# A change to a kernel

A Trainium2 kernel in raw Bass for eight cores. Each change is traced through the code before it is run; then its result is given, and at the end why.

## The inputs

From the reference program:

~~~python
D_MODEL = 1024
BATCH = 4
SEQ = 4096
DEPTH = 1
CTX_LEN = 256
GRID_W = 64
HEAD_DIM = 128
N_HEADS_GDN = 4
N_HEADS_RET = 4
W_GDN = N_HEADS_GDN * HEAD_DIM
W_RET = N_HEADS_RET * HEAD_DIM
MIX_WIDTH = W_GDN + W_RET
IN_COLS = 4 * W_GDN + 4 * N_HEADS_GDN + 4 * W_RET
CONV_K = 5
CHUNK = 64
D_FF = ((8 * D_MODEL + 3 * 256 - 1) // (3 * 256)) * 256
ROPE_THETA = 10000.0
ROPE_SEQ_PAIRS = 16
ROPE_ROW_PAIRS = 24
ROPE_COL_PAIRS = 24
HALF = HEAD_DIM // 2
NORM_EPS = 1e-6
def setup_inputs(seed: int = 0) -> dict:
    key = jax.random.key(seed)
    ks = jax.random.split(key, 19)
    f32 = jnp.float32
    def nrm(k, shape, scale):
        return scale * jax.random.normal(k, shape, f32)
    x = nrm(ks[0], (BATCH, SEQ, D_MODEL), 1.0)
    c = nrm(ks[1], (BATCH, D_MODEL), 1.0)
    ctx = nrm(ks[2], (BATCH, CTX_LEN, D_MODEL), 1.0)
    c_ctx = nrm(ks[3], (D_MODEL,), 1.0)
    ada_w = nrm(ks[4], (DEPTH, D_MODEL, 6 * D_MODEL), D_MODEL ** -0.5)
    ada_b = nrm(ks[5], (DEPTH, 6 * D_MODEL), 0.02)
    norm_mix_g = 1.0 + nrm(ks[6], (DEPTH, D_MODEL), 0.05)
    norm_ffn_g = 1.0 + nrm(ks[7], (DEPTH, D_MODEL), 0.05)
    w_in = nrm(ks[8], (DEPTH, D_MODEL, IN_COLS), D_MODEL ** -0.5)
    conv_w = nrm(ks[9], (DEPTH, CONV_K, 3 * W_GDN), CONV_K ** -0.5)
    gdn_a_log = jnp.log(jax.random.uniform(ks[10], (DEPTH, 2, N_HEADS_GDN), f32, 1.0, 16.0))
    dt = jnp.exp(jax.random.uniform(ks[11], (DEPTH, 2, N_HEADS_GDN), f32, math.log(1e-3), math.log(1e-1)))
    gdn_dt_bias = dt + jnp.log(-jnp.expm1(-dt))
    gdn_norm_g = 1.0 + nrm(ks[12], (DEPTH, HEAD_DIM), 0.05)
    heads = jnp.arange(N_HEADS_RET, dtype=f32)
    ret_decay_logit = jnp.log(2.0 ** (5.0 + heads) - 1.0) + nrm(ks[13], (DEPTH, 2, N_HEADS_RET), 0.01)
    ret_norm_g = 1.0 + nrm(ks[14], (DEPTH, HEAD_DIM), 0.05)
    w_out = nrm(ks[15], (DEPTH, MIX_WIDTH, D_MODEL), MIX_WIDTH ** -0.5)
    w_ffn_in = nrm(ks[16], (DEPTH, D_MODEL, 2 * D_FF), D_MODEL ** -0.5)
    w_ffn_out = nrm(ks[17], (DEPTH, D_FF, D_MODEL), D_FF ** -0.5)
    final_g = 1.0 + nrm(ks[18], (D_MODEL,), 0.05)
    return {"x": x, "c": c, "ctx": ctx, "c_ctx": c_ctx, "ada_w": ada_w, "ada_b": ada_b,
            "norm_mix_g": norm_mix_g, "norm_ffn_g": norm_ffn_g, "w_in": w_in, "conv_w": conv_w,
            "gdn_a_log": gdn_a_log, "gdn_dt_bias": gdn_dt_bias, "gdn_norm_g": gdn_norm_g,
            "ret_decay_logit": ret_decay_logit, "ret_norm_g": ret_norm_g, "w_out": w_out,
            "w_ffn_in": w_ffn_in, "w_ffn_out": w_ffn_out, "final_g": final_g}
~~~

## The kernel

This version passes the check below. Parts that the changes do not touch are left out, as marked.

~~~python
import contextlib
import numpy as np
import concourse.bass as bass
import concourse.mybir as mybir
from concourse.bass_utils import run_bass_kernel_spmd
F32 = mybir.dt.float32
BF16 = mybir.dt.bfloat16
U8 = mybir.dt.uint8
AF = mybir.ActivationFunctionType
ALU = mybir.AluOpType
CTX, LAT, DM, HD, C = 256, 4096, 1024, 128, 128
T = CTX + LAT
NCH = T // C
OWN0, OWN1 = 2, 18
NOWN = 16
DFF = 2816
EPS = 1e-6
QS = float(HD) ** -0.5
CB_I, CB_MI, CB_MS, CB_LM, CB_DIST, CB_ONES, NCB = 0, 1, 3, 5, 19, 21, 22
RO_GN, RO_RN, RO_AL, RO_DTB, RO_RL, NRS = 0, 128, 256, 264, 272, 280
RO_FG, RO_B1, RO_B2, NRO = 280, 1304, 2328, 3352
class Signal:
    counting = True
    def __init__(self, sem):
        self.sem = sem
        self.n = 0
        self.value = {}
    def up(self, *keys, by=1):
        self.n += by
        if Signal.counting:
            for k in keys:
                self.value[k] = self.n
        return self.sem, by
    def dma(self, *keys):
        return self.up(*keys, by=16)
    def at(self, *key):
        k = key[0] if len(key) == 1 else key
        if Signal.counting:
            return self.sem, 1
        return self.sem, self.value[k]
class Nothing:
    def then_inc(self, sem, by):
        return self
class Engine:
    def __init__(self, real):
        self.real = real
        self.had = {}
    def wait_ge(self, sem, value):
        if self.real is None or self.had.get(sem.num, 0) >= value:
            return
        self.had[sem.num] = value
        self.real.wait_ge(sem, value)
    def matmul(self, out, lhsT, rhs, start=True, stop=True):
        return self.real.matmul(out, lhsT, rhs, start=start, stop=stop) if self.real else Nothing()
    def transpose(self, out, in_, ident):
        return self.real.transpose(out, in_, ident) if self.real else Nothing()
    def activation(self, out, in_, func, **kw):
        return self.real.activation(out, in_, func, **kw) if self.real else Nothing()
    def copy(self, out, in_):
        return self.real.copy(out, in_) if self.real else Nothing()
    def tensor_copy(self, out, in_):
        return self.real.tensor_copy(out, in_) if self.real else Nothing()
    def tensor_tensor(self, out, a, b, op):
        return self.real.tensor_tensor(out, a, b, op) if self.real else Nothing()
    def tensor_scalar(self, out, a, s1, s2, op0, op1=None):
        if not self.real:
            return Nothing()
        if op1 is None:
            return self.real.tensor_scalar(out, a, s1, None, op0)
        return self.real.tensor_scalar(out, a, s1, s2, op0, op1)
    def scalar_tensor_tensor(self, out, a, s, b, op0, op1):
        return self.real.scalar_tensor_tensor(out, a, s, b, op0, op1) if self.real else Nothing()
    def copy_predicated(self, out, mask, data):
        return self.real.copy_predicated(out, mask, data) if self.real else Nothing()
    def memset(self, out, v):
        return self.real.memset(out, v) if self.real else Nothing()
    def dma_start(self, out, in_):
        return self.real.dma_start(out=out, in_=in_) if self.real else Nothing()
    def drain(self):
        return self.real.drain() if self.real else Nothing()
def interleave(gens):
    gens = list(gens)
    while gens:
        nxt = []
        for g in gens:
            try:
                yield next(g)
                nxt.append(g)
            except StopIteration:
                pass
        gens = nxt
def chain(gs):
    for g in gs:
        yield from g
def delayed(g, n):
    for _ in range(n):
        yield None
    yield from g
def prep_steps(g):
    for k in ("kp", "dec", "nA", "init"):
        yield (k, g, 0)
    for l in range(2, 8):
        yield ("X", g, l)
        yield ("ED", g, l)
def scan_steps(g, j):
    yield ("pk", g, j)
    yield ("pv", g, j)
    if g["full"]:
        yield ("pq", g, j)
    yield ("S", g, j)
def gdn_groups():
    fg = [(0, c0, [0, 1]) for c0 in [0] + list(range(OWN0, OWN1, 2))]
    rg = [(1, c0, [1, 0]) for c0 in [0] + list(range(NCH - 2, OWN0 - 1, -2))]
    out = []
    i = k = 0
    while i < len(fg) or k < len(rg):
        if k < len(rg):
            out.append(rg[k]); k += 1
        if i < len(fg) and k * len(fg) >= i * len(rg):
            out.append(fg[i]); i += 1
    last = {}
    groups = []
    for n, (d, c0, order) in enumerate(out):
        groups.append(dict(n=n, d=d, c0=c0, order=order, t=n % 4, s=n % 8, full=OWN0 <= c0 < OWN1))
    for g in groups:
        g["before"] = []
        for j in g["order"]:
            g["before"].append(last.get(g["d"]))
            last[g["d"]] = g["c0"] + j
    return groups
def gdn_schedule(groups):
    out = []
    prev = []
    for w0 in range(0, len(groups) + 4, 4):
        wave = groups[w0:w0 + 4]
        gens = [delayed(prep_steps(g), i) for i, g in enumerate(wave)]
        for d in range(2):
            sc = [scan_steps(g, j) for g in prev if g["d"] == d for j in range(2)]
            if sc:
                gens.append(chain(sc))
        out += [s for s in interleave(gens) if s is not None]
        prev = wave
    return out
def ret_schedule():
    def step(d, c):
        if OWN0 <= c < OWN1:
            yield ("qk", d, c)
        yield ("S", d, c)
    def batch():
        yield ("kz", 1, 0)
        yield ("batch", 1, 0)
# ... lines 152 to 154 left out
def build():
    nc = bass.Bass("TRN2", target_bir_lowering=False)
    def IN(name, shape):
        return nc.dram_tensor(name, list(shape), F32, kind="ExternalInput").ap()
# ... lines 159 to 164 left out
    out = nc.dram_tensor("out", [2048, DM], F32, kind="ExternalOutput").ap()
    adv = ada_w.rearrange("(k p) n -> p k n", p=128)
    wv = w_in.rearrange("(k p) n -> p k n", p=128)
    wov = w_out.rearrange("(k p) n -> p k n", p=128)
    wfov = w_fo.rearrange("(k p) n -> p k n", p=128)
    wfiv = w_fi.rearrange("(k p) n -> p k n", p=128)
    top = contextlib.ExitStack()
    def sig(name):
        return Signal(top.enter_context(nc.semaphore(name)))
    def SB(stack, name, shape, dt):
        return stack.enter_context(nc.sbuf_tensor(name, list(shape), dt))
    with top:
        banks = [top.enter_context(nc.psum_tensor("bank%d" % i, [128, 512], F32)) for i in range(8)]
        def bank16(i):
            return banks[i][:, :].bitcast(BF16)
# ... lines 180 to 184 left out
        idb = SB(top, "idb", [128, 128], BF16)
        def cb(i):
            i = i - 14 if i >= CB_DIST else i
            return cstf[:, i * 128:(i + 1) * 128]
        ones_f = cb(CB_ONES)
        MI = [cb(CB_MI), cb(CB_MI + 1)]; MS = [cb(CB_MS), cb(CB_MS + 1)]; DIST = [cb(CB_DIST), cb(CB_DIST + 1)]
        def LM8(d, l):
            return lm8[:, d * 7 + (l - 1), :, :]
        modT = SB(top, "modT", [128, 48, 2], F32)
        g1row = SB(top, "g1row", [128, DM], BF16); g2row = SB(top, "g2row", [128, DM], BF16)
        sc1 = SB(top, "sc1", [128, 8, 4], F32)
        sc2 = SB(top, "sc2", [128, 8, 2], F32)
# ... lines 197 to 206 left out
        yT = SB(top, "yT", [128, 8, 2048], BF16)
# ... lines 208 to 235 left out
        W_ = 256
        def bfv(base, k):
            return base[:, k * W_:(k + 1) * W_].rearrange("p (g x) -> p g x", x=128)
        def f32v(base, k):
            return base[:, k * W_:(k + 2) * W_].bitcast(F32).rearrange("p (g x) -> p g x", x=128)
# ... lines 241 to 267 left out
        wo = SB(top, "wo", [128, 8, DM], BF16)
        fgrow = SB(top, "fgrow", [128, DM], F32)
        wfo = SB(top, "wfo", [128, 22, DM], BF16)
        wst = [SB(top, "wst%d" % i, [128, 8, 512], BF16) for i in range(2)]
        x1 = SB(top, "x1", [128, 4, DM], F32)
        h2T = SB(top, "h2T", [128, 8, 512], BF16)
        aT = SB(top, "aT", [128, 22, 512], BF16)
        xob = [SB(top, "xob%d" % i, [128, DM], F32) for i in range(2)]
        fsq = [SB(top, "fsq%d" % i, [128, DM], BF16) for i in range(2)]
        fss = [SB(top, "fss%d" % i, [128, 4], F32) for i in range(2)]
        fxn = [SB(top, "fxn%d" % i, [128, DM], BF16) for i in range(2)]
        sg = [SB(top, "sg%d" % i, [128, 4, 512], BF16) for i in range(2)]
        ob = [SB(top, "ob%d" % i, [128, DM], F32) for i in range(2)]
        d_cst = sig("d_cst"); d_lmf = sig("d_lmf"); const = sig("const"); stage = sig("stage")
        d_cv = sig("d_cv"); d_bias = sig("d_bias"); d_adw = [sig("d_adw%d" % i) for i in range(2)]
        scv_ok = sig("scv_ok"); scb_ok = sig("scb_ok"); ada = sig("ada"); grow = sig("grow"); mod = sig("mod")
        d_xt = [sig("d_xt%d" % i) for i in range(2)]
# ... lines 285 to 298 left out
        d_row = sig("d_row"); d_ob = [sig("d_ob%d" % i) for i in range(2)]; wo_dve = sig("wo_dve"); wo_pool = sig("wo_pool")
        d_xo = [sig("d_xo%d" % i) for i in range(2)]; x1p = sig("x1p"); x1_ok = sig("x1_ok"); f_rstd = sig("f_rstd"); f_xn = sig("f_xn")
        f_tr = sig("f_tr"); f_ha = sig("f_ha"); f_hd = sig("f_hd"); d_wst = [sig("d_wst%d" % i) for i in range(2)]
        ffp = sig("ffp"); f_sg = sig("f_sg"); f_aT = sig("f_aT"); wfo_ok = sig("wfo_ok"); fop = sig("fop"); x2 = sig("x2")
        o_rstd = sig("o_rstd"); o_ok = sig("o_ok"); d_out = [sig("d_out%d" % i) for i in range(2)]
# ... lines 304 to 310 left out
        def bc(ap2d, n=2):
            return ap2d.unsqueeze(1).to_broadcast([128, n, 128])
        def fl(ap):
            return ap.rearrange("p g x -> p (g x)")
        def end_of(e, k):
            e.drain().then_inc(*stage.up((k, e.real is None)))
            e.wait_ge(stage.sem, 4 * k)
        def sp_program(sp):
# ... lines 319 to 338 left out
            sp.wait_ge(stage.sem, 4 * 3)
            sp.dma_start(fgrow[:], rowc[:, RO_FG:RO_FG + DM]).then_inc(*d_row.dma("fg"))
            for k in range(8):
                if k >= 2:
                    sp.wait_ge(*(wo_dve if k % 2 else wo_pool).at(k - 2))
                sp.dma_start(ob[k % 2][:], wov[:, k, :]).then_inc(*d_ob[k % 2].dma(("wo", k)))
            for grp in range(4):
                for bb in range(4):
                    blk = grp * 4 + bb
                    if blk >= 2:
                        sp.wait_ge(*x1_ok.at(blk - 2, 1))
                    sp.dma_start(xob[blk % 2][:], xo[blk * 128:(blk + 1) * 128, :]).then_inc(*d_xo[blk % 2].dma(blk))
                if grp == 0:
                    for j in range(22):
                        if j >= 2:
                            sp.wait_ge(*wfo_ok.at(j - 2))
                        else:
                            sp.wait_ge(*(wo_dve if j else wo_pool).at(6 + j))
                        sp.dma_start(ob[j % 2][:], wfov[:, j, :]).then_inc(*d_ob[j % 2].dma(("wfo", j)))
                for bb in range(4):
                    blk = grp * 4 + bb
                    sp.wait_ge(*o_ok.at(blk))
                    sp.dma_start(out[blk * 128:(blk + 1) * 128, :], ob[blk % 2][:]).then_inc(*d_out[blk % 2].dma(blk))
            sp.wait_ge(*d_out[0].at(14))
            sp.wait_ge(*d_out[1].at(15))
        def pe_program(pe):
            pe.wait_ge(*scv_ok.at("scv"))
# ... lines 366 to 535 left out
        def pe_ret(pe, h):
# ... lines 537 to 609 left out
            for oc in own:
                pe.wait_ge(*on_pool.at(h, oc))
                if oc >= 2:
                    pe.wait_ge(*y_ok.at(h, oc - 2))
                pe.transpose(bank16(6 + oc % 2)[:, 0:128], ysc[oc % 2][:], idb[:]).then_inc(*on_pe.up((h, oc)))
            pe.wait_ge(*y_ok.at(h, 15))
        def pe_ffn(pe):
            pe.wait_ge(*wo_dve.at(7))
            pe.wait_ge(*wo_pool.at(6))
            nst = 0
            for grp in range(4):
                for bb in range(4):
                    blk = grp * 4 + bb
                    for hf in range(2):
                        if blk >= 1:
                            pe.wait_ge(*x1_ok.at(blk - 1, hf))
                        if grp >= 1:
                            pe.wait_ge(*x2.at(blk - 1 if bb == 0 else grp * 4 - 1, 1))
                        for k in range(8):
                            m = pe.matmul(banks[hf][:, :], yT[:, k, blk * 128:(blk + 1) * 128], wo[:, k, hf * 512:(hf + 1) * 512], k == 0, k == 7)
                        m.then_inc(*x1p.up((blk, hf)))
                    pe.wait_ge(*f_xn.at(blk))
                    if blk >= 1:
                        pe.wait_ge(*f_ha.at(blk - 1))
                        pe.wait_ge(*f_hd.at(blk - 1))
                    for k in range(8):
                        m = pe.transpose(bank16(2 + k // 4)[:, (k % 4) * 128:(k % 4 + 1) * 128], fxn[blk % 2][:, k * 128:(k + 1) * 128], idb[:])
                    m.then_inc(*f_tr.up(blk))
                pe.wait_ge(*f_ha.at(grp * 4 + 3))
                pe.wait_ge(*f_hd.at(grp * 4 + 3))
                for j0 in range(0, 22, 4):
                    nj = min(4, 22 - j0)
                    pe.wait_ge(*d_wst[nst % 2].at(nst))
                    for jj in range(nj):
                        j = j0 + jj
                        if j >= 2:
                            pe.wait_ge(*f_sg.at(grp, j - 2))
                        elif grp >= 1:
                            pe.wait_ge(*f_sg.at(grp - 1, 20 + j))
                        for k in range(8):
                            m = pe.matmul(banks[4 + j % 2][:, :], wst[nst % 2][:, k, jj * 128:(jj + 1) * 128], h2T[:, k, :], k == 0, k == 7)
                        m.then_inc(*ffp.up((grp, "g", j), ("wst", nst)))
                    nst += 1
                    pe.wait_ge(*d_wst[nst % 2].at(nst))
                    for jj in range(nj):
                        j = j0 + jj
                        if j >= 2:
                            pe.wait_ge(*f_aT.at(grp, j - 2))
                        elif grp >= 1:
                            pe.wait_ge(*f_aT.at(grp - 1, 20 + j))
                        for k in range(8):
                            m = pe.matmul(banks[6 + j % 2][:, :], wst[nst % 2][:, k, jj * 128:(jj + 1) * 128], h2T[:, k, :], k == 0, k == 7)
                        m.then_inc(*ffp.up((grp, "u", j), ("wst", nst)))
                    nst += 1
                pe.wait_ge(*f_aT.at(grp, 21))
                pe.wait_ge(*wfo_ok.at(21))
                for bb in range(4):
                    blk = grp * 4 + bb
                    for hf in range(2):
                        if bb >= 1:
                            pe.wait_ge(*x2.at(blk - 1, hf))
                        for j in range(22):
                            m = pe.matmul(banks[hf][:, :], aT[:, j, bb * 128:(bb + 1) * 128], wfo[:, j, hf * 512:(hf + 1) * 512], j == 0, j == 21)
                        m.then_inc(*fop.up((blk, hf)))
        def act_program(act):
            act.wait_ge(*d_cv.at("cv"))
# ... lines 676 to 807 left out
        def act_ret(act, h):
# ... lines 809 to 863 left out
            for oc in own:
                act.wait_ge(*on_pe.at(h, oc))
                act.copy(yT[:, h, oc * 128:(oc + 1) * 128], bank16(6 + oc % 2)[:, 0:128]).then_inc(*y_ok.up((h, oc)))
        def act_ffn(act):
            for grp in range(4):
                for bb in range(4):
                    blk = grp * 4 + bb
                    i = blk % 2
                    act.wait_ge(*x1_ok.at(blk, 1))
                    if blk >= 2:
                        act.wait_ge(*f_xn.at(blk - 2))
                    if grp >= 1:
                        act.wait_ge(*o_ok.at(grp * 4 - 1))
                    act.activation(fsq[i][:], x1[:, bb, :], AF.Square, accum_out=fss[i][:, 0:1]).then_inc(*f_rstd.up(("sq", blk)))
                    act.wait_ge(*f_rstd.at("sq", blk))
                    act.activation(fss[i][:, 1:2], fss[i][:, 0:1], AF.Ln, bias=EPS, scale=1.0 / DM).then_inc(*f_rstd.up(("ln", blk)))
                    act.wait_ge(*f_rstd.at("ln", blk))
                    act.activation(fss[i][:, 2:3], fss[i][:, 1:2], AF.Exp, scale=-0.5).then_inc(*f_rstd.up(("rs", blk)))
                    act.wait_ge(*f_tr.at(blk))
                    for k in range(4):
                        m = act.activation(h2T[:, k, bb * 128:(bb + 1) * 128], bank16(2)[:, k * 128:(k + 1) * 128], AF.Identity,
                                           bias=sc2[:, k, 1:2], scale=sc2[:, k, 0:1])
                    m.then_inc(*f_ha.up(blk))
                for j in range(22):
                    act.wait_ge(*ffp.at(grp, "g", j))
                    if j >= 8:
                        act.wait_ge(*f_aT.at(grp, j - 8))
                    act.activation(sg[(j // 4) % 2][:, j % 4, :], banks[4 + j % 2][:, :], AF.Silu).then_inc(*f_sg.up((grp, j)))
                for bb in range(4):
                    blk = grp * 4 + bb
                    i = blk % 2
                    act.wait_ge(*x2.at(blk, 1))
                    if blk >= 2:
                        act.wait_ge(*o_ok.at(blk - 2))
                    act.activation(fsq[i][:], x1[:, bb, :], AF.Square, accum_out=fss[i][:, 0:1]).then_inc(*o_rstd.up(("sq", blk)))
                    act.wait_ge(*o_rstd.at("sq", blk))
                    act.activation(fss[i][:, 1:2], fss[i][:, 0:1], AF.Ln, bias=EPS, scale=1.0 / DM).then_inc(*o_rstd.up(("ln", blk)))
                    act.wait_ge(*o_rstd.at("ln", blk))
                    act.activation(fss[i][:, 2:3], fss[i][:, 1:2], AF.Exp, scale=-0.5).then_inc(*o_rstd.up(("rs", blk)))
        def dve_program(dve):
# ... lines 904 to 907 left out
            dve.tensor_copy(idb[:], cstf[:, 0:128]).then_inc(*const.up("idb"))
# ... lines 909 to 923 left out
            dve.tensor_copy(sc2[:, :, 1], modT[:, 24:32, 0]).then_inc(*mod.up("sc2"))
# ... lines 925 to 1058 left out
        def dve_rope(dve, i, bank, c0, G):
            pv3 = bank[:, 0:G * 128].rearrange("p (g x) -> p g x", x=128)
            t1 = pv3[:, :, 0:64]; t2 = pv3[:, :, 64:128]
            cosv = cs_sb[:, c0:c0 + G, 0:64]; sinv = cs_sb[:, c0:c0 + G, 64:128]
            dve.tensor_tensor(rts[i][:, 0, 0:G, :], t1, cosv, ALU.mult)
            dve.tensor_tensor(rts[i][:, 1, 0:G, :], t2, sinv, ALU.mult)
            dve.tensor_tensor(rts[i][:, 2, 0:G, :], t1, sinv, ALU.mult)
            return dve.tensor_tensor(rts[i][:, 3, 0:G, :], t2, cosv, ALU.mult)
# ... lines 1067 to 1134 left out
        def dve_ffn(dve):
            for k in range(1, 8, 2):
                dve.wait_ge(*d_ob[1].at("wo", k))
                dve.tensor_tensor(wo[:, k, :], ob[1][:], g1row[:], ALU.mult).then_inc(*wo_dve.up(k))
            for grp in range(4):
                for bb in range(4):
                    blk = grp * 4 + bb
                    i = blk % 2
                    dve.wait_ge(*d_xo[i].at(blk))
                    if grp >= 1:
                        dve.wait_ge(*o_ok.at(grp * 4 - 1))
                    for hf in range(2):
                        dve.wait_ge(*x1p.at(blk, hf))
                        dve.tensor_tensor(x1[:, bb, hf * 512:(hf + 1) * 512], banks[hf][:, :], xob[i][:, hf * 512:(hf + 1) * 512], ALU.add).then_inc(*x1_ok.up((blk, hf)))
                    dve.wait_ge(*f_rstd.at("rs", blk))
                    if blk >= 2:
                        dve.wait_ge(*f_tr.at(blk - 2))
                    dve.tensor_scalar(fxn[i][:], x1[:, bb, :], fss[i][:, 2:3], None, ALU.mult).then_inc(*f_xn.up(blk))
                    dve.wait_ge(*f_tr.at(blk))
                    for k in range(4, 8):
                        m = dve.tensor_scalar(h2T[:, k, bb * 128:(bb + 1) * 128], bank16(3)[:, (k - 4) * 128:(k - 3) * 128],
                                              sc2[:, k, 0:1], sc2[:, k, 1:2], ALU.mult, ALU.add)
                    m.then_inc(*f_hd.up(blk))
                for j in range(22):
                    dve.wait_ge(*ffp.at(grp, "u", j))
                    dve.wait_ge(*f_sg.at(grp, j))
                    if grp >= 1:
                        dve.wait_ge(*fop.at(grp * 4 - 1, 1))
                    dve.tensor_tensor(aT[:, j, :], banks[6 + j % 2][:, :], sg[(j // 4) % 2][:, j % 4, :], ALU.mult).then_inc(*f_aT.up((grp, j)))
                    if grp == 0:
                        dve.wait_ge(*d_ob[j % 2].at("wfo", j))
                        dve.tensor_tensor(wfo[:, j, :], ob[j % 2][:], g2row[:], ALU.mult).then_inc(*wfo_ok.up(j))
                for bb in range(4):
                    blk = grp * 4 + bb
                    i = blk % 2
                    for hf in range(2):
                        dve.wait_ge(*fop.at(blk, hf))
                        dve.wait_ge(*f_xn.at(grp * 4 + 3))
                        dve.tensor_tensor(x1[:, bb, hf * 512:(hf + 1) * 512], banks[hf][:, :], x1[:, bb, hf * 512:(hf + 1) * 512], ALU.add).then_inc(*x2.up((blk, hf)))
                    dve.wait_ge(*o_rstd.at("rs", blk))
                    if blk >= 2:
                        dve.wait_ge(*d_out[i].at(blk - 2))
                    else:
                        dve.wait_ge(*wfo_ok.at(21))
                    dve.wait_ge(*d_row.at("fg"))
                    dve.scalar_tensor_tensor(ob[i][:], x1[:, bb, :], fss[i][:, 2:3], fgrow[:], ALU.mult, ALU.mult).then_inc(*o_ok.up(blk))
        def pool_program(pool):
            end_of(pool, 1)
            pool.dma_start(wab[:], w_ab.rearrange("(k p) n -> p k n", p=128)).then_inc(*d_wab.dma("wab"))
            for h in range(4):
                for w, col in (("k", 512 + h * 128), ("v", 1024 + h * 128), ("q", h * 128), ("z", 1536 + h * 128)):
                    if w == "k" and h > 0:
                        pool.wait_ge(*zp.at(h - 1, 15))
                    elif w == "v":
                        pool.wait_ge(*proj.at(h, "k", 8))
                    elif w == "q":
                        pool.wait_ge(*proj.at(h, "v", 8))
                    elif w == "z":
                        pool.wait_ge(*proj.at(h, "q", 4))
                    pool.dma_start(wq[:], wv[:, :, col:col + 128]).then_inc(*d_wq.dma((h, w)))
                pool.wait_ge(*q_ok.at(h))
                if h > 0:
                    pool.wait_ge(*y_ok.at(h - 1, 15))
                for d in range(2):
                    pool.memset(Sf[d][:], 0.0)
                    pool.memset(Sb[d][:], 0.0)
                pool.memset(oacc[:], 0.0).then_inc(*zero.up(h))
                pool.wait_ge(*zero.at(h))
                pool_waves(pool, h)
                for oc in own:
                    pool.wait_ge(*on_dve.at(h, oc))
                    if oc >= 2:
                        pool.wait_ge(*on_pe.at(h, oc - 2))
                    else:
                        pool.wait_ge(*z_ok.at(h, 15))
                    pool.tensor_tensor(ysc[oc % 2][:], junk[:, 128 + (oc % 2) * 128:256 + (oc % 2) * 128], zs[:, oc, :], ALU.mult).then_inc(*on_pool.up((h, oc)))
            end_of(pool, 2)
            for c0, G in kgroups:
                m = pool.dma_start(cs_sb[:, c0:c0 + G, :], cs[:, c0:c0 + G, :])
                m.then_inc(*d_cs.dma("all"))
            for h in range(4, 8):
                pool_ret(pool, h)
            end_of(pool, 3)
            pool_ffn(pool)
# ... lines 1219 to 1251 left out
        def pool_first(h, c):
            return order_of[c] == 0
# ... lines 1254 to 1307 left out
        def pool_ffn(pool):
            for k in range(0, 8, 2):
                pool.wait_ge(*d_ob[0].at("wo", k))
                pool.tensor_tensor(wo[:, k, :], ob[0][:], g1row[:], ALU.mult).then_inc(*wo_pool.up(k))
            nst = 0
            for grp in range(4):
                for j0 in range(0, 22, 4):
                    nj = min(4, 22 - j0)
                    for half in range(2):
                        if nst >= 2:
                            pool.wait_ge(*ffp.at("wst", nst - 2))
                        pool.dma_start(wst[nst % 2][:, :, 0:nj * 128], wfiv[:, :, half * DFF + j0 * 128:half * DFF + (j0 + nj) * 128]).then_inc(*d_wst[nst % 2].dma(nst))
                        nst += 1
        programs = dict(sync=sp_program, tensor=pe_program, scalar=act_program, vector=dve_program, gpsimd=pool_program)
        signals = [s for s in locals().values() if isinstance(s, Signal)]
        signals += [s for ring in (d_adw, d_xt, d_rw, d_ob, d_xo, d_wst, d_out) for s in ring]
# ... lines 1324 to 1336 left out
def _flipseq(a):
    return np.concatenate([a[:CTX][::-1], a[CTX:][::-1]], axis=0)
def _rope_tables():
    rows = LAT // 64
    row = np.repeat(np.arange(rows, dtype=np.float32), 64)
    col = np.tile(np.arange(64, dtype=np.float32), rows)
# ... lines 1343 to 1345 left out
    def aa(pos, n):
        inv = (np.float32(10000.0) ** (-np.arange(n, dtype=np.float32) / np.float32(n))).astype(np.float32)
        return pos[:, None] * inv[None, :]
# ... lines 1349 to 1450 left out
~~~

## The check

Each version is built for the chip and then run in the instruction-level simulator with its race detector on. The run must end, and the outputs must be finite and agree with the reference within bounds. A version can fail by a data race, a semaphore race, a deadlock, NaN or inf, wrong values, a read of memory that it has not written, or a refusal by the build. The simulator fills memory that was never written with NaN and refuses most reads of bytes that still belong to an earlier tile.

## Change 1, to the kernel above

~~~diff
--- before.py
+++ after.py
@@ -268,16 +268,16 @@
         wo = SB(top, "wo", [128, 8, DM], BF16)
         fgrow = SB(top, "fgrow", [128, DM], F32)
         wfo = SB(top, "wfo", [128, 22, DM], BF16)
-        wst = [SB(top, "wst%d" % i, [128, 8, 512], BF16) for i in range(2)]
-        x1 = SB(top, "x1", [128, 4, DM], F32)
-        h2T = SB(top, "h2T", [128, 8, 512], BF16)
+        wst = [SB(top, "wst%d" % i, [128, 8, 2, 256], BF16) for i in range(3)]
+        x1 = [SB(top, "x1%d" % i, [128, 4, DM], F32) for i in range(2)]
         aT = SB(top, "aT", [128, 22, 512], BF16)
-        xob = [SB(top, "xob%d" % i, [128, DM], F32) for i in range(2)]
-        fsq = [SB(top, "fsq%d" % i, [128, DM], BF16) for i in range(2)]
-        fss = [SB(top, "fss%d" % i, [128, 4], F32) for i in range(2)]
+        fsq = SB(top, "fsq", [128, DM], BF16)
+        fss = [SB(top, "fss%d" % i, [128, 4], F32) for i in range(2)]; oss2 = [SB(top, "oss2%d" % i, [128, 4], F32) for i in range(2)]
         fxn = [SB(top, "fxn%d" % i, [128, DM], BF16) for i in range(2)]
-        sg = [SB(top, "sg%d" % i, [128, 4, 512], BF16) for i in range(2)]
+        sg = [SB(top, "sg%d" % i, [128, 512], BF16) for i in range(3)]
         ob = [SB(top, "ob%d" % i, [128, DM], F32) for i in range(2)]
+        wstage = [x1[1][:, i, :] for i in range(3)]
+        wstage += [aT[:, 4 * i:4 * i + 4, :].rearrange("p a x -> p (a x)").bitcast(F32) for i in range(5)]
         d_cst = sig("d_cst"); d_lmf = sig("d_lmf"); const = sig("const"); stage = sig("stage")
         d_cv = sig("d_cv"); d_bias = sig("d_bias"); d_adw = [sig("d_adw%d" % i) for i in range(2)]
         scv_ok = sig("scv_ok"); scb_ok = sig("scb_ok"); ada = sig("ada"); grow = sig("grow"); mod = sig("mod")
@@ -296,10 +296,10 @@
         r_k = sig("r_k"); r_v = sig("r_v"); r_q = sig("r_q"); r_z = sig("r_z"); r_rot = sig("r_rot"); r_kt = sig("r_kt"); r_qt = sig("r_qt")
         r_ktp = sig("r_ktp"); r_qtp = sig("r_qtp"); r_kT = sig("r_kT"); r_vt = sig("r_vt"); r_qT = sig("r_qT"); r_zs = sig("r_zs")
         rc_act = sig("rc_act"); rc_dve = sig("rc_dve"); kz = sig("kz"); kzp = sig("kzp")
-        d_row = sig("d_row"); d_ob = [sig("d_ob%d" % i) for i in range(2)]; wo_dve = sig("wo_dve"); wo_pool = sig("wo_pool")
-        d_xo = [sig("d_xo%d" % i) for i in range(2)]; x1p = sig("x1p"); x1_ok = sig("x1_ok"); f_rstd = sig("f_rstd"); f_xn = sig("f_xn")
-        f_tr = sig("f_tr"); f_ha = sig("f_ha"); f_hd = sig("f_hd"); d_wst = [sig("d_wst%d" % i) for i in range(2)]
-        ffp = sig("ffp"); f_sg = sig("f_sg"); f_aT = sig("f_aT"); wfo_ok = sig("wfo_ok"); fop = sig("fop"); x2 = sig("x2")
+        d_row = sig("d_row"); d_wo = sig("d_wo"); d_ob = [sig("d_ob%d" % i) for i in range(2)]; wo_dve = sig("wo_dve"); wo_pool = sig("wo_pool")
+        d_x1 = [sig("d_x1%d" % i) for i in range(4)]; x1p = sig("x1p"); x1_ok = sig("x1_ok"); f_rstd = sig("f_rstd"); f_xn = sig("f_xn")
+        f_tr = sig("f_tr"); f_ha = sig("f_ha"); f_hd = sig("f_hd"); d_wst = [sig("d_wst%d" % i) for i in range(3)]
+        ffg = sig("ffg"); ffu = sig("ffu"); f_sg = sig("f_sg"); f_aT = sig("f_aT"); wfo_ok = sig("wfo_ok"); fop = sig("fop"); x2 = sig("x2")
         o_rstd = sig("o_rstd"); o_ok = sig("o_ok"); d_out = [sig("d_out%d" % i) for i in range(2)]
         groups = gdn_groups()
         waves = gdn_schedule(groups)
@@ -339,26 +339,23 @@
             sp.wait_ge(stage.sem, 4 * 3)
             sp.dma_start(fgrow[:], rowc[:, RO_FG:RO_FG + DM]).then_inc(*d_row.dma("fg"))
             for k in range(8):
-                if k >= 2:
-                    sp.wait_ge(*(wo_dve if k % 2 else wo_pool).at(k - 2))
-                sp.dma_start(ob[k % 2][:], wov[:, k, :]).then_inc(*d_ob[k % 2].dma(("wo", k)))
-            for grp in range(4):
-                for bb in range(4):
-                    blk = grp * 4 + bb
-                    if blk >= 2:
-                        sp.wait_ge(*x1_ok.at(blk - 2, 1))
-                    sp.dma_start(xob[blk % 2][:], xo[blk * 128:(blk + 1) * 128, :]).then_inc(*d_xo[blk % 2].dma(blk))
-                if grp == 0:
-                    for j in range(22):
-                        if j >= 2:
-                            sp.wait_ge(*wfo_ok.at(j - 2))
-                        else:
-                            sp.wait_ge(*(wo_dve if j else wo_pool).at(6 + j))
-                        sp.dma_start(ob[j % 2][:], wfov[:, j, :]).then_inc(*d_ob[j % 2].dma(("wfo", j)))
-                for bb in range(4):
-                    blk = grp * 4 + bb
-                    sp.wait_ge(*o_ok.at(blk))
-                    sp.dma_start(out[blk * 128:(blk + 1) * 128, :], ob[blk % 2][:]).then_inc(*d_out[blk % 2].dma(blk))
+                sp.dma_start(wstage[k], wov[:, k, :]).then_inc(*d_wo.dma(k))
+            for bb in range(4):
+                sp.dma_start(x1[0][:, bb, :], xo[bb * 128:(bb + 1) * 128, :]).then_inc(*d_x1[bb].dma(bb))
+            for j in range(2):
+                sp.dma_start(ob[j][:], wfov[:, j, :]).then_inc(*d_ob[j].dma(("wfo", j)))
+            sp.wait_ge(*wo_dve.at("staged"))
+            sp.wait_ge(*wo_pool.at("staged"))
+            for bb in range(4):
+                sp.dma_start(x1[1][:, bb, :], xo[(4 + bb) * 128:(5 + bb) * 128, :]).then_inc(*d_x1[bb].dma(4 + bb))
+            for j in range(2, 22):
+                sp.wait_ge(*wfo_ok.at(j - 2))
+                sp.dma_start(ob[j % 2][:], wfov[:, j, :]).then_inc(*d_ob[j % 2].dma(("wfo", j)))
+            for blk in range(16):
+                sp.wait_ge(*o_ok.at(blk))
+                sp.dma_start(out[blk * 128:(blk + 1) * 128, :], ob[blk % 2][:]).then_inc(*d_out[blk % 2].dma(blk))
+                if blk < 8:
+                    sp.dma_start(x1[blk // 4][:, blk % 4, :], xo[(blk + 8) * 128:(blk + 9) * 128, :]).then_inc(*d_x1[blk % 4].dma(blk + 8))
             sp.wait_ge(*d_out[0].at(14))
             sp.wait_ge(*d_out[1].at(15))
         def pe_program(pe):
@@ -613,62 +610,68 @@
                     pe.wait_ge(*y_ok.at(h, oc - 2))
                 pe.transpose(bank16(6 + oc % 2)[:, 0:128], ysc[oc % 2][:], idb[:]).then_inc(*on_pe.up((h, oc)))
             pe.wait_ge(*y_ok.at(h, 15))
+        def pe_outproj(pe, blk):
+            for hf in range(2):
+                if blk >= 1:
+                    pe.wait_ge(*x1_ok.at(blk - 1, hf))
+                if 4 <= blk and blk % 4 == 0 and blk >= 8:
+                    pe.wait_ge(*x2.at(blk - 5, hf))
+                for k in range(8):
+                    m = pe.matmul(banks[hf][:, :], yT[:, k, blk * 128:(blk + 1) * 128], wo[:, k, hf * 512:(hf + 1) * 512], k == 0, k == 7)
+                m.then_inc(*x1p.up((blk, hf)))
+        def pe_normT(pe, blk):
+            pe.wait_ge(*f_xn.at(blk))
+            if blk >= 1:
+                pe.wait_ge(*f_ha.at(blk - 1))
+                pe.wait_ge(*f_hd.at(blk - 1))
+            for k in range(8):
+                m = pe.transpose(bank16(2 + k // 4)[:, (k % 4) * 128:(k % 4 + 1) * 128], fxn[blk % 2][:, k * 128:(k + 1) * 128], idb[:])
+            m.then_inc(*f_tr.up(blk))
         def pe_ffn(pe):
-            pe.wait_ge(*wo_dve.at(7))
-            pe.wait_ge(*wo_pool.at(6))
-            nst = 0
+            pe.wait_ge(*wo_dve.at("staged"))
+            pe.wait_ge(*wo_pool.at("staged"))
+            for bb in range(4):
+                pe_outproj(pe, bb)
+                if bb:
+                    pe_normT(pe, bb - 1)
+            pe_normT(pe, 3)
             for grp in range(4):
-                for bb in range(4):
-                    blk = grp * 4 + bb
-                    for hf in range(2):
-                        if blk >= 1:
-                            pe.wait_ge(*x1_ok.at(blk - 1, hf))
-                        if grp >= 1:
-                            pe.wait_ge(*x2.at(blk - 1 if bb == 0 else grp * 4 - 1, 1))
-                        for k in range(8):
-                            m = pe.matmul(banks[hf][:, :], yT[:, k, blk * 128:(blk + 1) * 128], wo[:, k, hf * 512:(hf + 1) * 512], k == 0, k == 7)
-                        m.then_inc(*x1p.up((blk, hf)))
-                    pe.wait_ge(*f_xn.at(blk))
-                    if blk >= 1:
-                        pe.wait_ge(*f_ha.at(blk - 1))
-                        pe.wait_ge(*f_hd.at(blk - 1))
-                    for k in range(8):
-                        m = pe.transpose(bank16(2 + k // 4)[:, (k % 4) * 128:(k % 4 + 1) * 128], fxn[blk % 2][:, k * 128:(k + 1) * 128], idb[:])
-                    m.then_inc(*f_tr.up(blk))
                 pe.wait_ge(*f_ha.at(grp * 4 + 3))
                 pe.wait_ge(*f_hd.at(grp * 4 + 3))
-                for j0 in range(0, 22, 4):
-                    nj = min(4, 22 - j0)
-                    pe.wait_ge(*d_wst[nst % 2].at(nst))
-                    for jj in range(nj):
-                        j = j0 + jj
-                        if j >= 2:
-                            pe.wait_ge(*f_sg.at(grp, j - 2))
-                        elif grp >= 1:
-                            pe.wait_ge(*f_sg.at(grp - 1, 20 + j))
-                        for k in range(8):
-                            m = pe.matmul(banks[4 + j % 2][:, :], wst[nst % 2][:, k, jj * 128:(jj + 1) * 128], h2T[:, k, :], k == 0, k == 7)
-                        m.then_inc(*ffp.up((grp, "g", j), ("wst", nst)))
-                    nst += 1
-                    pe.wait_ge(*d_wst[nst % 2].at(nst))
-                    for jj in range(nj):
-                        j = j0 + jj
-                        if j >= 2:
-                            pe.wait_ge(*f_aT.at(grp, j - 2))
-                        elif grp >= 1:
-                            pe.wait_ge(*f_aT.at(grp - 1, 20 + j))
-                        for k in range(8):
-                            m = pe.matmul(banks[6 + j % 2][:, :], wst[nst % 2][:, k, jj * 128:(jj + 1) * 128], h2T[:, k, :], k == 0, k == 7)
-                        m.then_inc(*ffp.up((grp, "u", j), ("wst", nst)))
-                    nst += 1
-                pe.wait_ge(*f_aT.at(grp, 21))
-                pe.wait_ge(*wfo_ok.at(21))
+                for j in range(22):
+                    t = grp * 11 + j // 2
+                    if j % 2 == 0:
+                        pe.wait_ge(*d_wst[t % 3].at(t))
+                    if j >= 2:
+                        pe.wait_ge(*f_sg.at(grp, j - 2))
+                    elif grp >= 1:
+                        pe.wait_ge(*f_sg.at(grp - 1, 20 + j))
+                    for k in range(8):
+                        m = pe.matmul(banks[4 + j % 2][:, :], wst[t % 3][:, k, 0, (j % 2) * 128:(j % 2 + 1) * 128], yT[:, k, grp * 512:(grp + 1) * 512], k == 0, k == 7)
+                    m.then_inc(*ffg.up((grp, j)))
+                    if j >= 2:
+                        pe.wait_ge(*f_aT.at(grp, j - 2))
+                    elif grp >= 1:
+                        pe.wait_ge(*f_aT.at(grp - 1, 20 + j))
+                    for k in range(8):
+                        m = pe.matmul(banks[6 + j % 2][:, :], wst[t % 3][:, k, 1, (j % 2) * 128:(j % 2 + 1) * 128], yT[:, k, grp * 512:(grp + 1) * 512], k == 0, k == 7)
+                    m.then_inc(*ffu.up((grp, j), ("wst", t)))
+                    if grp < 3 and j in (2, 6, 10, 14):
+                        pe_outproj(pe, grp * 4 + 4 + (j - 2) // 4)
+                    if grp < 3 and j in (6, 10, 14, 18):
+                        pe_normT(pe, grp * 4 + 4 + (j - 6) // 4)
+                if grp < 3:
+                    pe.wait_ge(*x1_ok.at(grp * 4 + 7, 1))
                 for bb in range(4):
                     blk = grp * 4 + bb
                     for hf in range(2):
                         if bb >= 1:
                             pe.wait_ge(*x2.at(blk - 1, hf))
                         for j in range(22):
+                            if blk == 0:
+                                pe.wait_ge(*wfo_ok.at(j))
+                            if bb == 0:
+                                pe.wait_ge(*f_aT.at(grp, j))
                             m = pe.matmul(banks[hf][:, :], aT[:, j, bb * 128:(bb + 1) * 128], wfo[:, j, hf * 512:(hf + 1) * 512], j == 0, j == 21)
                         m.then_inc(*fop.up((blk, hf)))
         def act_program(act):
@@ -864,42 +867,52 @@
             for oc in own:
                 act.wait_ge(*on_pe.at(h, oc))
                 act.copy(yT[:, h, oc * 128:(oc + 1) * 128], bank16(6 + oc % 2)[:, 0:128]).then_inc(*y_ok.up((h, oc)))
+        def act_norm(act, blk):
+            i = blk % 2
+            act.wait_ge(*x1_ok.at(blk, 1))
+            if blk >= 2:
+                act.wait_ge(*f_xn.at(blk - 2))
+            act.activation(fsq[:], x1[blk // 4 % 2][:, blk % 4, :], AF.Square, accum_out=fss[i][:, 0:1]).then_inc(*f_rstd.up(("sq", blk)))
+            act.wait_ge(*f_rstd.at("sq", blk))
+            act.activation(fss[i][:, 1:2], fss[i][:, 0:1], AF.Ln, bias=EPS, scale=1.0 / DM).then_inc(*f_rstd.up(("ln", blk)))
+            act.wait_ge(*f_rstd.at("ln", blk))
+            act.activation(fss[i][:, 2:3], fss[i][:, 1:2], AF.Exp, scale=-0.5).then_inc(*f_rstd.up(("rs", blk)))
+        def act_h2T(act, blk):
+            act.wait_ge(*f_tr.at(blk))
+            for k in range(4):
+                m = act.activation(yT[:, k, blk * 128:(blk + 1) * 128], bank16(2)[:, k * 128:(k + 1) * 128], AF.Identity,
+                                   bias=sc2[:, k, 1:2], scale=sc2[:, k, 0:1])
+            m.then_inc(*f_ha.up(blk))
         def act_ffn(act):
+            for bb in range(4):
+                act_norm(act, bb)
+                act_h2T(act, bb)
             for grp in range(4):
-                for bb in range(4):
-                    blk = grp * 4 + bb
-                    i = blk % 2
-                    act.wait_ge(*x1_ok.at(blk, 1))
-                    if blk >= 2:
-                        act.wait_ge(*f_xn.at(blk - 2))
-                    if grp >= 1:
-                        act.wait_ge(*o_ok.at(grp * 4 - 1))
-                    act.activation(fsq[i][:], x1[:, bb, :], AF.Square, accum_out=fss[i][:, 0:1]).then_inc(*f_rstd.up(("sq", blk)))
-                    act.wait_ge(*f_rstd.at("sq", blk))
-                    act.activation(fss[i][:, 1:2], fss[i][:, 0:1], AF.Ln, bias=EPS, scale=1.0 / DM).then_inc(*f_rstd.up(("ln", blk)))
-                    act.wait_ge(*f_rstd.at("ln", blk))
-                    act.activation(fss[i][:, 2:3], fss[i][:, 1:2], AF.Exp, scale=-0.5).then_inc(*f_rstd.up(("rs", blk)))
-                    act.wait_ge(*f_tr.at(blk))
-                    for k in range(4):
-                        m = act.activation(h2T[:, k, bb * 128:(bb + 1) * 128], bank16(2)[:, k * 128:(k + 1) * 128], AF.Identity,
-                                           bias=sc2[:, k, 1:2], scale=sc2[:, k, 0:1])
-                    m.then_inc(*f_ha.up(blk))
                 for j in range(22):
-                    act.wait_ge(*ffp.at(grp, "g", j))
-                    if j >= 8:
-                        act.wait_ge(*f_aT.at(grp, j - 8))
-                    act.activation(sg[(j // 4) % 2][:, j % 4, :], banks[4 + j % 2][:, :], AF.Silu).then_inc(*f_sg.up((grp, j)))
+                    act.wait_ge(*ffg.at(grp, j))
+                    if j >= 3:
+                        act.wait_ge(*f_aT.at(grp, j - 3))
+                    elif grp:
+                        act.wait_ge(*f_aT.at(grp - 1, 21))
+                    act.activation(sg[j % 3][:], banks[4 + j % 2][:, :], AF.Silu).then_inc(*f_sg.up((grp, j)))
+                    if grp < 3 and j in (4, 8, 12, 16):
+                        act_norm(act, grp * 4 + 4 + (j - 4) // 4)
+                    if grp < 3 and j in (7, 11, 15, 19):
+                        act_h2T(act, grp * 4 + 4 + (j - 7) // 4)
                 for bb in range(4):
                     blk = grp * 4 + bb
                     i = blk % 2
                     act.wait_ge(*x2.at(blk, 1))
                     if blk >= 2:
                         act.wait_ge(*o_ok.at(blk - 2))
-                    act.activation(fsq[i][:], x1[:, bb, :], AF.Square, accum_out=fss[i][:, 0:1]).then_inc(*o_rstd.up(("sq", blk)))
+                    act.wait_ge(*f_rstd.at("sq", min(grp * 4 + 7, 15)))
+                    if bb:
+                        act.wait_ge(*o_rstd.at("sq", blk - 1))
+                    act.activation(fsq[:], x1[grp % 2][:, bb, :], AF.Square, accum_out=oss2[i][:, 0:1]).then_inc(*o_rstd.up(("sq", blk)))
                     act.wait_ge(*o_rstd.at("sq", blk))
-                    act.activation(fss[i][:, 1:2], fss[i][:, 0:1], AF.Ln, bias=EPS, scale=1.0 / DM).then_inc(*o_rstd.up(("ln", blk)))
+                    act.activation(oss2[i][:, 1:2], oss2[i][:, 0:1], AF.Ln, bias=EPS, scale=1.0 / DM).then_inc(*o_rstd.up(("ln", blk)))
                     act.wait_ge(*o_rstd.at("ln", blk))
-                    act.activation(fss[i][:, 2:3], fss[i][:, 1:2], AF.Exp, scale=-0.5).then_inc(*o_rstd.up(("rs", blk)))
+                    act.activation(oss2[i][:, 2:3], oss2[i][:, 1:2], AF.Exp, scale=-0.5).then_inc(*o_rstd.up(("rs", blk)))
         def dve_program(dve):
             dve.wait_ge(*d_lmf.at("lmf"))
             for g in range(2):
@@ -1132,52 +1145,66 @@
                 if oc >= 2:
                     dve.wait_ge(*on_pool.at(h, oc - 2))
                 dve.tensor_scalar(junkE[:, 2 * (oc % 2), :], oacc[:, oc, :], ross[:, 0, oc:oc + 1], ross[:, 3, oc:oc + 1], ALU.subtract, ALU.mult).then_inc(*on_dve.up((h, oc)))
+        def dve_x1(dve, blk):
+            x = x1[blk // 4 % 2]
+            dve.wait_ge(*d_x1[blk % 4].at(blk))
+            for hf in range(2):
+                dve.wait_ge(*x1p.at(blk, hf))
+                dve.tensor_tensor(x[:, blk % 4, hf * 512:(hf + 1) * 512], banks[hf][:, :], x[:, blk % 4, hf * 512:(hf + 1) * 512], ALU.add).then_inc(*x1_ok.up((blk, hf)))
+        def dve_xn(dve, blk):
+            i = blk % 2
+            dve.wait_ge(*f_rstd.at("rs", blk))
+            if blk >= 2:
+                dve.wait_ge(*f_tr.at(blk - 2))
+            dve.tensor_scalar(fxn[i][:], x1[blk // 4 % 2][:, blk % 4, :], fss[i][:, 2:3], None, ALU.mult).then_inc(*f_xn.up(blk))
+        def dve_h2T(dve, blk):
+            dve.wait_ge(*f_tr.at(blk))
+            for k in range(4, 8):
+                m = dve.tensor_scalar(yT[:, k, blk * 128:(blk + 1) * 128], bank16(3)[:, (k - 4) * 128:(k - 3) * 128],
+                                      sc2[:, k, 0:1], sc2[:, k, 1:2], ALU.mult, ALU.add)
+            m.then_inc(*f_hd.up(blk))
         def dve_ffn(dve):
-            for k in range(1, 8, 2):
-                dve.wait_ge(*d_ob[1].at("wo", k))
-                dve.tensor_tensor(wo[:, k, :], ob[1][:], g1row[:], ALU.mult).then_inc(*wo_dve.up(k))
+            for k in (1, 3, 4, 5, 6, 7):
+                dve.wait_ge(*d_wo.at(k))
+                m = dve.tensor_tensor(wo[:, k, :], wstage[k], g1row[:], ALU.mult)
+            m.then_inc(*wo_dve.up("staged"))
+            for bb in range(4):
+                dve_x1(dve, bb)
+                dve_xn(dve, bb)
+                dve_h2T(dve, bb)
             for grp in range(4):
-                for bb in range(4):
-                    blk = grp * 4 + bb
-                    i = blk % 2
-                    dve.wait_ge(*d_xo[i].at(blk))
-                    if grp >= 1:
-                        dve.wait_ge(*o_ok.at(grp * 4 - 1))
-                    for hf in range(2):
-                        dve.wait_ge(*x1p.at(blk, hf))
-                        dve.tensor_tensor(x1[:, bb, hf * 512:(hf + 1) * 512], banks[hf][:, :], xob[i][:, hf * 512:(hf + 1) * 512], ALU.add).then_inc(*x1_ok.up((blk, hf)))
-                    dve.wait_ge(*f_rstd.at("rs", blk))
-                    if blk >= 2:
-                        dve.wait_ge(*f_tr.at(blk - 2))
-                    dve.tensor_scalar(fxn[i][:], x1[:, bb, :], fss[i][:, 2:3], None, ALU.mult).then_inc(*f_xn.up(blk))
-                    dve.wait_ge(*f_tr.at(blk))
-                    for k in range(4, 8):
-                        m = dve.tensor_scalar(h2T[:, k, bb * 128:(bb + 1) * 128], bank16(3)[:, (k - 4) * 128:(k - 3) * 128],
-                                              sc2[:, k, 0:1], sc2[:, k, 1:2], ALU.mult, ALU.add)
-                    m.then_inc(*f_hd.up(blk))
                 for j in range(22):
-                    dve.wait_ge(*ffp.at(grp, "u", j))
+                    dve.wait_ge(*ffu.at(grp, j))
                     dve.wait_ge(*f_sg.at(grp, j))
                     if grp >= 1:
                         dve.wait_ge(*fop.at(grp * 4 - 1, 1))
-                    dve.tensor_tensor(aT[:, j, :], banks[6 + j % 2][:, :], sg[(j // 4) % 2][:, j % 4, :], ALU.mult).then_inc(*f_aT.up((grp, j)))
+                    else:
+                        dve.wait_ge(*wo_dve.at("staged"))
+                        dve.wait_ge(*wo_pool.at("staged"))
+                    dve.tensor_tensor(aT[:, j, :], banks[6 + j % 2][:, :], sg[j % 3][:], ALU.mult).then_inc(*f_aT.up((grp, j)))
                     if grp == 0:
                         dve.wait_ge(*d_ob[j % 2].at("wfo", j))
                         dve.tensor_tensor(wfo[:, j, :], ob[j % 2][:], g2row[:], ALU.mult).then_inc(*wfo_ok.up(j))
+                    if grp < 3 and j in (3, 7, 11, 15):
+                        dve_x1(dve, grp * 4 + 4 + (j - 3) // 4)
+                    if grp < 3 and j in (5, 9, 13, 17):
+                        dve_xn(dve, grp * 4 + 4 + (j - 5) // 4)
+                    if grp < 3 and j in (7, 11, 15, 19):
+                        dve_h2T(dve, grp * 4 + 4 + (j - 7) // 4)
                 for bb in range(4):
                     blk = grp * 4 + bb
                     i = blk % 2
                     for hf in range(2):
                         dve.wait_ge(*fop.at(blk, hf))
                         dve.wait_ge(*f_xn.at(grp * 4 + 3))
-                        dve.tensor_tensor(x1[:, bb, hf * 512:(hf + 1) * 512], banks[hf][:, :], x1[:, bb, hf * 512:(hf + 1) * 512], ALU.add).then_inc(*x2.up((blk, hf)))
+                        dve.tensor_tensor(x1[grp % 2][:, bb, hf * 512:(hf + 1) * 512], banks[hf][:, :], x1[grp % 2][:, bb, hf * 512:(hf + 1) * 512], ALU.add).then_inc(*x2.up((blk, hf)))
                     dve.wait_ge(*o_rstd.at("rs", blk))
                     if blk >= 2:
                         dve.wait_ge(*d_out[i].at(blk - 2))
                     else:
                         dve.wait_ge(*wfo_ok.at(21))
                     dve.wait_ge(*d_row.at("fg"))
-                    dve.scalar_tensor_tensor(ob[i][:], x1[:, bb, :], fss[i][:, 2:3], fgrow[:], ALU.mult, ALU.mult).then_inc(*o_ok.up(blk))
+                    dve.scalar_tensor_tensor(ob[i][:], x1[grp % 2][:, bb, :], oss2[i][:, 2:3], fgrow[:], ALU.mult, ALU.mult).then_inc(*o_ok.up(blk))
         def pool_program(pool):
             end_of(pool, 1)
             pool.dma_start(wab[:], w_ab.rearrange("(k p) n -> p k n", p=128)).then_inc(*d_wab.dma("wab"))
@@ -1306,21 +1333,20 @@
                 pool.wait_ge(*on_pool.at(h, "g", oc))
                 pool.tensor_tensor(ysc[i][:], junkE[:, 2 * i + 1, :], zs[:, oc, :], ALU.mult).then_inc(*on_pool.up((h, oc)))
         def pool_ffn(pool):
-            for k in range(0, 8, 2):
-                pool.wait_ge(*d_ob[0].at("wo", k))
-                pool.tensor_tensor(wo[:, k, :], ob[0][:], g1row[:], ALU.mult).then_inc(*wo_pool.up(k))
-            nst = 0
-            for grp in range(4):
-                for j0 in range(0, 22, 4):
-                    nj = min(4, 22 - j0)
-                    for half in range(2):
-                        if nst >= 2:
-                            pool.wait_ge(*ffp.at("wst", nst - 2))
-                        pool.dma_start(wst[nst % 2][:, :, 0:nj * 128], wfiv[:, :, half * DFF + j0 * 128:half * DFF + (j0 + nj) * 128]).then_inc(*d_wst[nst % 2].dma(nst))
-                        nst += 1
+            for t in range(44):
+                if t >= 3:
+                    pool.wait_ge(*ffu.at("wst", t - 3))
+                for half in range(2):
+                    c = half * DFF + (t % 11) * 256
+                    pool.dma_start(wst[t % 3][:, :, half, :], wfiv[:, :, c:c + 256]).then_inc(*d_wst[t % 3].dma(t))
+                if t == 2:
+                    for k in (0, 2):
+                        pool.wait_ge(*d_wo.at(k))
+                        m = pool.tensor_tensor(wo[:, k, :], wstage[k], g1row[:], ALU.mult)
+                    m.then_inc(*wo_pool.up("staged"))
         programs = dict(sync=sp_program, tensor=pe_program, scalar=act_program, vector=dve_program, gpsimd=pool_program)
         signals = [s for s in locals().values() if isinstance(s, Signal)]
-        signals += [s for ring in (d_adw, d_xt, d_rw, d_ob, d_xo, d_wst, d_out) for s in ring]
+        signals += [s for ring in (d_adw, d_xt, d_rw, d_ob, d_x1, d_wst, d_out) for s in ring]
         Signal.counting = True
         for p in programs.values():
             p(Engine(None))
~~~

### Trace

1. Hunks in order.
- Allocations: `wst` becomes three [128,8,2,256] slots, and `x1` becomes two buffers. `h2T` and `xob` go. `fsq` is single, `oss2` is new and `sg` is three [128,512] slots. `wstage` is eight views into `x1[1]` and `aT`.
- Semaphores: `d_wo`, four `d_x1`, three `d_wst`, and `ffg`/`ffu` in place of `ffp`.
- SP: eight `wo` loads, `xo` loads straight into `x1`, and `wfo` and output loops.
- PE: `pe_outproj` and `pe_normT` are interleaved into the gate/up loop; normalised h goes into `yT`.
- ACT and DVE: matching helpers at fixed j. DVE scales six `wo` rows.
- Pool: 44 `wst` trips, and `wo` rows 0 and 2.
- Signal ring list: `d_xo` becomes `d_x1`.

2. Space and views. Per partition, `wst` goes 16 to 24 KiB, `x1` 16 to 32, `h2T` loses 8, `xob` loses 8, `fsq` goes 4 to 2 and `sg` 8 to 3, so the net is about +1 KiB. The full total cannot be formed because other allocations are left out. `aT[:, 4*i:4*i+4, :]` is 2048 bf16, or 1024 fp32, which is one `wov` row. Five views use `aT` rows 0..19. `wst` as [128,8,2,256] takes `wst[t % 3][:, :, half, :]`, and the source `wfiv[:, :, c:c + 256]` has the same [128,8,256] shape.

3. `wo` loads. SP runs `sp.dma_start(wstage[k], wov[:, k, :]).then_inc(*d_wo.dma(k))` for k = 0..7 with no wait between trips. `Signal.dma` adds 16, so the recorded values are 16, 32, 48, ... 128. Readers: DVE waits `d_wo.at(k)` for k = 1,3,4,5,6,7 (32, 64, 80, 96, 112, 128), and Pool waits for 16 and 48. Question: does `d_wo >= 32` show that rows 0 and 1 have landed?
The removed code had `sp.wait_ge(*(wo_dve if k % 2 else wo_pool).at(k - 2))` and two semaphores, so each held at most one load in flight. Now eight loads on one HWDGE row share one count. The Trainium skill's DMA page states that the increment is counted by up to 16 engines that finish independently, and that completion is not FIFO per issuing engine. It also says that two in-flight DMAs on one semaphore let a threshold pass on the later DMA's early increments. So `d_wo >= 16` can be met by, say, ten increments of load 0 and six of load 1. Pool may then multiply `wstage[0]` while some of its partitions are still being written. Only the value 128 is certain to mean that everything has landed. Nothing else orders these reads: `fgrow` and stage 3 come earlier. This is a wait that different increments can meet.

4. `d_x1`, first trips. SP issues bb = 0..3 with `d_x1[bb].dma(bb)`, value 16 on each of four semaphores, which alone is sound. After `sp.wait_ge(*wo_dve.at("staged"))` and the Pool one, it issues 4+bb on the same `d_x1[bb]`, value 32. Do the staged waits show that load bb has landed? `staged` follows waits on `d_wo` only; DVE first waits `d_x1[0].at(0)` in `dve_x1`, after the staged increment. Loads bb and 4+bb may thus both be in flight, and `d_x1[bb] >= 16` can be met by a mixture of the two. This is a second instance of the same fault, later in the program.

5. `d_x1`, later trips. Load blk+8 follows `o_ok.at(blk)`. For blk = 0, DVE has already waited `d_x1[0].at(4)` at grp 0, j = 3, long before `o_ok(0)`. For blk = 4, load 12 follows `o_ok(4)`, and `d_x1[0].at(8)` was waited in grp 1 at j = 3. One load is in flight per semaphore there. The destination `x1[0][:, 0, :]` has been read by the output multiply that signals `o_ok(0)`, and ACT's Square came before that through `o_rstd`. Ordered.

6. `d_wst`. Two DMAs per trip both add 16, and `at(t)` takes the later value: 32 on first use, 64 on second. Both halves are required together, so mixing inside a trip is harmless. Trip 3 waits `ffu.at("wst", 0)`, the up matmul of j = 1, which follows PE's wait for trip 0's full 32. One trip per slot is in flight. Last trip, t = 43, slot 1, waits on trip 40.

7. `d_ob`. `wfo` j = 0 and 1 go to separate semaphores. j = 2 waits `wfo_ok.at(0)`, which follows DVE's wait on `d_ob[0]`. Sound.

8. Staging overlap. `aT` row 0 is rewritten by DVE at grp 0 after `wo_dve.at("staged")` and `wo_pool.at("staged")`. Rows 0..2 of `x1[1]` are rewritten by SP only after both. DVE's signal is on k = 7 only, and its queue is strict FIFO. On Pool, the wait on the second multiply's completion covers all eight cores, and each core runs its share in order.

9. Cyclic waits in grp 0. PE issues outproj 4 after j = 2. DVE does x1 of block 4 after aT j = 3. ACT's norm 4 follows its j = 4 Silu and waits `x1_ok(4,1)`. DVE xn 4 follows j = 5 and needs ACT's rs. PE at j = 6 issues outproj 5, needing `x1_ok(4)`, then normT 4, needing `f_xn(4)`. ACT h2T 4 after j = 7 needs `f_tr(4)`, PE at j = 6. PE's j = 8 gate needs `f_sg(6)`. No edge points forward. The last trip, normT 7 at j = 18, needs xn 7 at DVE j = 17; ACT h2T 7 comes after j = 19.

10. PSUM and `yT`. Banks 0 and 1: outproj 5 waits `x1_ok(4,hf)`; outproj 8 waits `x2(3,hf)`; the grp 0 down projection waits `x1_ok(7,1)`. `yT` columns of block 4 are overwritten only after `f_tr(4)`, which PE signals after outproj 4 has read them. Gate matmuls wait `f_ha(3)` and `f_hd(3)`. Each closes on a printed wait.

11. Small buffers. `sg[j % 3]` is protected by `f_aT(grp, j - 3)`, and at a new group by `f_aT(grp - 1, 21)`. `fsq` rewriting follows the waited `sq` values of both kinds. `oss2[i]` waits `o_ok(blk - 2)`.

12. Weighing. The interleaving, slots and banks hold up. What fails is the sharing of semaphores among DMAs in flight: first `d_wo`, on every schedule eight deep with intermediate thresholds, then `d_x1` for bb and 4+bb. The reads of `wstage` could also be reported as data races, but the ambiguity lies in the wait itself and is met at the first `d_wo` wait. The forecast is a semaphore race on `d_wo`.

Verdict before the run: it fails with a semaphore race (chance of passing: 9 in 100).

### Result

The version failed with a semaphore race.

~~~text
SemaphoreRace: Pool (I-36732) waits for semaphore $195 d_wo >= 16, which can be met by SP (I-140) (incremented it to 16) and also by SP (I-147) (incremented it to 128): on hardware the wait may pass after either.
~~~

## Trying a fix

Step 3 found this: Pool (I-36732) waits on `$195 d_wo >= 16` for row 0 (SP I-140), which row 7 (I-147, count 128) can also meet. Every `d_wo` wait must count all eight loads. Step 4's second load on `d_x1[bb]` must wait for the first.

~~~diff
--- before.py
+++ after.py
@@ -348,4 +348,5 @@
             sp.wait_ge(*wo_pool.at("staged"))
             for bb in range(4):
+                sp.wait_ge(*d_x1[bb].at(bb))
                 sp.dma_start(x1[1][:, bb, :], xo[(4 + bb) * 128:(5 + bb) * 128, :]).then_inc(*d_x1[bb].dma(4 + bb))
             for j in range(2, 22):
@@ -1166,5 +1167,5 @@
         def dve_ffn(dve):
             for k in (1, 3, 4, 5, 6, 7):
-                dve.wait_ge(*d_wo.at(k))
+                dve.wait_ge(*d_wo.at(7))
                 m = dve.tensor_tensor(wo[:, k, :], wstage[k], g1row[:], ALU.mult)
             m.then_inc(*wo_dve.up("staged"))
@@ -1342,5 +1343,5 @@
                 if t == 2:
                     for k in (0, 2):
-                        pool.wait_ge(*d_wo.at(k))
+                        pool.wait_ge(*d_wo.at(7))
                         m = pool.tensor_tensor(wo[:, k, :], wstage[k], g1row[:], ALU.mult)
                     m.then_inc(*wo_pool.up("staged"))
~~~

The count 128 needs all eight `d_wo` increments, so no subset passes either consumer. SP sees `d_x1[bb]` at 16 before it issues load 4+bb, which orders the increment to 32 after the counted one. The new waits depend only on loads already issued, so they add no cycle, and no space or semaphore is added. Printed slot, bank and `yT` handoffs recount cleanly; a fault hidden in the large interleaving, or behind left-out lines, is the remaining risk. Chance of passing: 88 in 100.

The patched version passed the check.

The run confirms that counting all eight `wo` loads clears the reported race; the patched version was not run on a chip. It orders more than needed: no row is scaled before all have landed, so that overlap goes. A semaphore per load would also clear the race and keep the overlap. "Depend only on loads already issued" fits SP's wait alone; the DVE and Pool waits add no cycle because SP issues all eight `wo` loads without waiting for either engine in between. That `d_x1` hunk, for step 4, was not tested alone.

## Why change 1 failed

The deciding rule is the Trainium skill's DMA page: a DMA's engines finish independently, and two in-flight DMAs on one semaphore let a threshold pass on the later one's increments. A chip could be harmed: the page reports stale partitions measured from such sharing. Before the change two `d_ob` semaphores, with `wo_dve`/`wo_pool` waits before each reload, kept one load per semaphore in flight.

The trace in hindsight. Step 3 decided it, and its remark that only 128 is certain is what the patch uses. Step 4's doubt, `d_x1[bb]` shared by blocks bb and 4+bb, was not reported by the first run, though the printed code bears it out; the patched version orders the second load after SP's wait for the first, but no run tested that line alone.

Step 12's "intermediate thresholds" fits every `d_wo` wait but DVE's last, for k = 7, which is 128, the full total. In the failing version that wait also makes step 8 hold: DVE's "staged" signal follows the landing of all eight loads, so no rewrite could overtake a load, though the multiplies gated by the earlier waits might read unfinished rows. The pass agrees with steps 5 to 11, in the simulator and for this schedule. Step 2's total rested on left-out allocations, and the build accepted the space.

To carry over. Count the DMA loads that can be in flight on each semaphore; where there is more than one, a wait below their full total does not in general show which of them have landed.
